# A change to a kernel

A Trainium2 kernel in raw Bass. Each change is traced through the code before it is run; then its result is given, and at the end why.

## The inputs

From the reference program:

~~~python
D_MODEL = 1024
BATCH = 1
SEQ = 256
DEPTH = 1
A_HEADS = 8
A_HEAD_DIM = 64
A_WIDTH = A_HEADS * A_HEAD_DIM
MOBA_BLOCK = 256
MOBA_TOPK = 3
MOBA_QCHUNK = 32
ROPE_THETA = 10000.0
B_HEADS = 4
B_HEAD_DIM = 128
B_WIDTH = B_HEADS * B_HEAD_DIM
MLSTM_CHUNK = 64
CONV_WIDTH = 4
D_FF = ((8 * D_MODEL + 3 * 256 - 1) // (3 * 256)) * 256
NORM_EPS = 1e-6
IN_SIZES = [A_WIDTH, A_WIDTH, A_WIDTH,
            2 * B_WIDTH,
            B_WIDTH, B_WIDTH,
            B_HEADS, B_HEADS,
            D_MODEL, D_MODEL]
IN_WIDTH = sum(IN_SIZES)
IN_SPLITS = [int(s) for s in np.cumsum(IN_SIZES)[:-1]]
DEPTH_2 = 2
CHUNK = 64
HEAD_DIM = 64
N_SELF_HEADS = 12
N_DIFF_HEADS = 6
N_MEM_HEADS = 4
N_MEM = 256
SELF_WIDTH = N_SELF_HEADS * HEAD_DIM
MEM_WIDTH = N_MEM_HEADS * HEAD_DIM
IN_WIDTH_2 = 3 * SELF_WIDTH + MEM_WIDTH
LEFT_CHUNKS = 8
BAND = (LEFT_CHUNKS + 1) * CHUNK
REL_CLIP = 128
N_REL = 2 * REL_CLIP + 1
Q_BLOCK = 128
D_FF_2 = 2816
EPS = 1e-6
NEG_INF = -1e30
N_MIXERS = 2
def setup_inputs(seed=0):
    out = dict(first_inputs(seed))
    for name, value in second_inputs(seed + 1).items():
        if name != "x":
            out[name + "_2"] = value
    return out
def setup_inputs(seed=0):
    import zlib
    import numpy as np
    out = dict(_drawn_inputs(seed))
    spreads = {}
    factors = {'norm_mix_g': 3.149,
     'b_igate': 64.0,
     'mlstm_norm_g': 6.111,
     'norm_ffn_g': 3.304,
     'ffn1_norm_2': 4.41,
     'mix_norm_2': 3.773,
     'mem_norm_2': 8.0,
     'mem_q_norm_2': 8.0,
     'mem_k_norm_2': 8.0,
     'a_q_norm_2': 8.0,
     'a_k_norm_2': 8.0,
     'a_rel_bias_2': 4.225,
     'b_q_norm_2': 8.0,
     'b_k_norm_2': 7.133,
     'b_lambda_k1_2': 5.093,
     'b_lambda_k2_2': 5.672,
     'b_subln_2': 51.632,
     'ffn2_norm_2': 5.145}
    for name, (base, spread) in spreads.items():
        noise = np.random.default_rng([zlib.crc32(name.encode()), seed]).standard_normal(out[name].shape)
        drawn = base * np.exp(spread * noise) if base else spread * noise
        out[name] = __import__('jax').numpy.asarray(drawn.astype(out[name].dtype))
    for name, factor in factors.items():
        out[name] = (out[name] * factor).astype(out[name].dtype)
    return out
~~~

## The kernel

This version passes the check below. Parts that the changes do not touch are left out, as marked.

~~~python
import math
from contextlib import ExitStack
import numpy as np
import concourse.bass as bass
from concourse import mybir
F32 = mybir.dt.float32
F32R = mybir.dt.float32r
I32 = mybir.dt.int32
ACT = mybir.ActivationFunctionType
ALU = mybir.AluOpType
AX_X = mybir.AxisListType.X
P = 128
SEQ = 256
DM = 1024
RT = SEQ // P
# ... lines 16 to 18 left out
AH, AD = 8, 64
# ... lines 20 to 24 left out
SW, MW = SH * HD, MH * HD
# ... lines 26 to 36 left out
MEMU = [96, 178]
# ... lines 38 to 46 left out
TURN_BANKS = {T_MIX: (4, 5, 6, 7), T_Y0: (4, 5, 2, 3), T_M0: (0, 1, 5, 7), T_M1: (0, 1, 5, 7)}
R_WO0, R_FF0, R_F1, R_WO1, R_F2, R_F3, R_WO2, R_F4 = range(8)
FFN_ROWS = [R_FF0, R_F1, R_F2, R_F3, R_F4]
def place(n, r):
    return 2 * n + r
FRS_READY = [1, 3, 4, 5, 6]
ITEMS = [("A", rt, a, -1) for rt in range(RT) for a in range(AH // 2)]
ITEMS += [("M", rt, a, -1) for rt in range(RT) for a in range(BH // 2)]
for _layer, _kinds in enumerate(("RXRR", "DXDD")):
    ITEMS += [(_kind, rt, a, _layer) for _kind in _kinds for rt in range(RT) for a in range(2)]
IT0 = [12, 28]
SOFT = np.cumsum([k != "M" for k, *_ in ITEMS]).tolist()
DIRECT = [layer == 0 for *_, layer in ITEMS]
NORMED = np.cumsum(DIRECT).tolist()
DIFF = np.cumsum([k == "D" for k, *_ in ITEMS]).tolist()
STREAM0 = 18
SLOTS = 60
Z_ORDER = (0, 3, 6, 9, 1, 4, 2, 5, 7, 8)
# ... lines 65 to 74 stand in the diff
Y_TURNS = {40: 0, 43: 1, 54: 2, 57: 3}
Y_OUT = {V_AT[0][4 * g + 3] + 1: g for g in range(4)}
Y_BANKS = (7, 0, 2, 0)
E0 = (2, 12)
SUB = {0: 0, 2: 1, 3: 2}
def tile_free(n):
    return ("cin", n - 5) if 6 <= n < 10 else ("stream", n + 1 if n < 6 else n - 3)
def turn_at(T, c):
# ... lines 83 to 88 stand in the diff
C_SEL = 1184
C_W = 1192
def shape_constants():
    c = np.zeros((P, C_W), np.float32)
    i = np.arange(P)
    c[:, C_ID:C_ID + P] = np.eye(P)
    c[:, C_MA + P:C_MA + 2 * P] = np.where(i[None, :] > i[:, None], MASKED, 0.0)
    c[:, C_TRI:C_TRI + P] = i[:, None] <= i[None, :]
    c[:, C_ONE:C_ONE + P] = 1.0
    half = AD // 2
    inv = np.float32(10000.0) ** (-np.arange(half, dtype=np.float32) / np.float32(half))
    for rt in range(RT):
        ang = ((rt * P + i).astype(np.float32)[:, None] * inv[None, :]).astype(np.float64)
        c[:, C_COS + rt * AD:C_COS + rt * AD + AD] = np.concatenate([np.cos(ang)] * 2, 1)
        c[:, C_SIN + rt * AD:C_SIN + rt * AD + AD] = np.concatenate([-np.sin(ang), np.sin(ang)], 1)
# ... lines 104 to 108 left out
def build(nc, t, out):
# ... lines 110 to 115 left out
    with ExitStack() as ctx:
# ... lines 117 to 123 left out
        xx = sb("xx", [P, KC, 2, SEQ], F32R)
# ... lines 125 to 129 left out
        memT = sb("memT", [P, KC, SEQ])
        work = sb("work", [P, 10752])
        sc = sb("sc", [P, 2, 512])
        pr = sb("pr", [P, 2, 512])
# ... lines 134 to 160 left out
        sums = sb("sums", [P, 2 * len(ITEMS)])
        nmax = sb("nmax", [P, 2 * len(ITEMS)])
        rec = sb("rec", [P, 48])
        cf = sb("cf", [P, 4])
        with nc.sbuf_tensor("first", [P, 2048], F32) as first, nc.sbuf_tensor("turned_a", [P, 2, 4, SEQ], F32R) as turned_a:
            qT, kT = turned_a[:, 0, :, :], turned_a[:, 1, :, :]
        heads_t = sb("heads_t", [P, 16, SEQ], F32R)
        ps = ctx.enter_context(nc.psum_tensor("ps", [P, 8, 512], F32))
# ... lines 169 to 178 left out
        qkb = region(5120, 2 * BH, SEQ)
        sga = region(7168, RT, DM)
        sgb = region(0, RT, DM, of=first)
        cin = region(0, 2 * BH, SEQ, of=first)
# ... lines 183 to 190 left out
        toep = region(6144, SH, SEQ)
        rt1 = region(6144, 512)
        rt2 = region(6656, 512)
        comb = region(9216, 2, SEQ)
        gain_fin = region(0, DM)
        a_lo = (hhi[:, :, :], hlo[:, :, :])
        def halves(v):
            return v.rearrange("p (a b) -> p a b", b=SEQ)
        def merged_at(b):
            v = slice(2 * b, 2 * b + 2)
            if b < 2:
                return xhi[:, v, :], xlo[:, v, :], 4 + b
            return halves(hhi[:, b - 2, :]), halves(hlo[:, b - 2, :]), b
        y_hi_at = (halves(hhi[:, 0, :]), halves(hhi[:, 1, :]), xhi[:, 4:6, :], xhi[:, 6:8, :])
        y_lo_at = (halves(hlo[:, 0, :]), halves(hlo[:, 1, :]), xlo[:, 4:6, :], xlo[:, 6:8, :])
        qmr = small[:, 136:144]
        def head_chunks(g, which, low):
            c = 8 * (g % 2) + (2 if which == "k" else 0) + (4 if low else 0)
            return heads_t[:, c:c + 2, :]
        rbc0, gate_t = memT[:, 0, :], memT[0:16, 2:4, :].rearrange("p a b -> p (a b)")
        rdg0 = memT[:, 1, :].rearrange("p (r c) -> p r c", r=RT)
        sil = pr[:, 0, :]
        hid = sc[:, 0, :]
        gsc = sc[:, 1, :]
        rsc, frs = small[:, 128:130], small[:, 130:132]
        rbc = sq[:, 0, 0:SEQ]
        rdg = sq[:, 1, 0:SEQ].rearrange("p (r c) -> p r c", r=RT)
        ups = pr[:, 1, :]
        def gate_parts(bank):
            return ps[:, bank:bank + 2, 0:SEQ], ps[:, bank:bank + 2, SEQ:2 * SEQ]
        def gain_col(n, c):
            return gcol[:, KC * n + c:KC * n + c + 1]
        ident = cst[:, C_ID:C_ID + P]
        const_full, cst_full, wif_full = sem("const_full"), sem("cst_full"), sem("wif_full")
        ident_full, warm_ready = sem("ident_full"), sem("warm_ready")
        half_full = [sem(f"half_full{u}") for u in range(2)]
        half_hi, half_lo = sem("half_hi"), sem("half_lo")
        x_full = [sem(f"x_full{h}") for h in range(2)]
        raw_full = [sem(f"raw_full{s}") for s in range(3)]
        gain_full = sem("gain_full")
        mem_full, toep_full, rel_full, relx_full = sem("mem_full"), sem("toep_full"), sem("rel_full"), sem("relx_full")
        memT_full, mem_hi, mem_lo, tile_ready = sem("memT_full"), sem("mem_hi"), sem("mem_lo"), sem("tile_ready")
        y_tr, y_hi, y_lo, sub_ready = sem("y_tr"), sem("y_hi"), sem("y_lo"), sem("sub_ready")
        out_full = sem("out_full")
        hi_done, lo_done, unit_used = sem("hi_done"), sem("lo_done"), sem("unit_used")
# ... lines 236 to 251 left out
        sc_ready, sc_read, p_ready, comb_ready = sem("sc_ready"), sem("sc_read"), sem("p_ready"), sem("comb_ready")
        pT_ready, pT_evac, pv_ready, o_evac, pn_ready = sem("pT_ready"), sem("pT_evac"), sem("pv_ready"), sem("o_evac"), sem("pn_ready")
# ... lines 254 to 269 left out
        def _(sp):
            def fill(u, slot, src, a):
                if not isinstance(u, int) or u >= 3:
                    sp.wait_ge(lo_done, u - 2)
                sp.dma_start(raw[:, slot, :].rearrange("p (a b) -> p a b", a=a), src)\
                    .then_inc(raw_full[slot], 16)
            def cols(w, k0, nk, c0, n):
                return w.rearrange("(k p) n -> p k n", p=P)[:, k0:k0 + nk, bass.ds(c0, n)]
# ... lines 278 to 349 left out
        def _(pool):
            def load(dst, src):
                pool.dma_start(dst, src).then_inc(const_full, 16)
# ... lines 353 to 368 left out
            def norm(n):
                for c in [place(n, r) for r in range(RT)]:
                    pool.wait_ge(sq_done, 2 * c + 2)
                    pool.tensor_scalar(ms[:, c:c + 1], ss[:, 2 * c:2 * c + 1], ss[:, 2 * c + 1:2 * c + 2], EPS,
                                       ALU.add, ALU.add)\
# ... lines 374 to 377 left out
            def head_norm(e, n, size):
                pool.wait_ge(hss_ready, e + 1)
                pool.tensor_scalar(hms[:, e % 4, 0:n], hss[:, e % 4, 0:n], 1.0 / size, EPS, ALU.mult, ALU.add)\
# ... lines 381 to 384 left out
            def sub_norm(j):
                pool.wait_ge(sub_sq, j + 1)
                pool.tensor_scalar(gms[:, j, :], gss[:, j, :], 1.0 / (2 * HD), EPS, ALU.mult, ALU.add).then_inc(sub_ms, 1)
                pool.wait_ge(sub_ms, j + 1)
                pool.tensor_tensor(grs[:, j, :], gms[:, j, :], mhalf[:, :].to_broadcast([P, 4]), ALU.pow).then_inc(sub_rs, 1)
            def query_norm(e, r):
                pool.wait_ge(hss_ready, e + 1)
                pool.tensor_scalar(hms[:, e % 4, 0:MH], hss[:, e % 4, 0:MH], 1.0 / HD, EPS, ALU.mult, ALU.add)\
# ... lines 393 to 400 left out
            pool.tensor_scalar(ms[:, 0:2], ss[:, 0:2], EPS, None, ALU.add).then_inc(pool_ms, 2)
# ... lines 402 to 406 left out
            with nc.allow_non_contiguous_dma(reason="small"):
# ... lines 408 to 411 left out
                for n, v in enumerate(col):
# ... lines 413 to 415 left out
            for n, v in enumerate(["b_q_norm_2", "b_k_norm_2"]):
                load(headg[:, n, :], across(t[v][0]))
            for n, v in enumerate(["b_lambda_q1_2", "b_lambda_k1_2", "b_lambda_q2_2", "b_lambda_k2_2"]):
# ... lines 419 to 434 left out
            diagonals = bass.AP(tensor=relx.tensor, offset=0, ap=[[1, P], [512, SH], [1, SEQ]])
# ... lines 436 to 463 left out
        def _(act):
# ... lines 465 to 477 left out
            def square(n, src, r, ready=None):
                for h in range(2):
# ... lines 480 to 483 left out
                    act.activation(xn[:, r, v], src[:, r, v], ACT.Square, scale=DM ** -0.5,
                                   accum_out=ss[:, c:c + 1]).then_inc(sq_done, 1)
            def turned(T, parts=range(4)):
                for b in parts:
                    act.wait_ge(tr_ps, 4 * T + b + 1)
                    bank = TURN_BANKS[T][b]
                    act.activation(xhi[:, 2 * b:2 * b + 2, :], halves(ps[:, bank, :]), ACT.Copy)\
                        .then_inc(xhi_done, 2)
            def turned_gain(T, n, half, part=range(4)):
                for c in [4 * half + i for i in part]:
                    bank, a = turn_at(T, c)
# ... lines 495 to 498 left out
                    act.activation(xhi[:, c, :], ps[:, bank, a:a + SEQ], ACT.Copy, scale=gain_col(n, c))\
                        .then_inc(xhi_done, 1)
            def boundary(T, n, idx, u, sums_of):
                square(sums_of, res, 0, (res_done, 4 * idx))
                turned_gain(T, n, 0)
                hi(u + 1, (u + 1) % 3)
                turned_gain(T, n, 1)
                square(sums_of, res, 1, (res_done, 4 * idx + 2))
                hi(u + 2, (u + 2) % 3)
                if sums_of != n:
                    for r in range(RT):
                        square(n, res, r, (xn_ready, 2 * r))
            def head_square(e, src, n, scale=1.0):
                if e >= 2:
                    act.wait_ge(hss_ready, e - 1)
                act.activation(sq[:, e % 2, 0:n], src, ACT.Square, scale=scale).then_inc(hsq_ready, 1)
            def exps(i):
                kind, r, a, L = ITEMS[i]
                nk = SEQ if kind == "X" else P * (r + 1)
                act.wait_ge(sc_read, i + 1)
                if i >= 2:
                    act.wait_ge(pT_ready, i - 1)
                for e in range(2):
                    ins = act.activation(pr[:, i % 2, 256 * e:256 * e + nk], sc[:, i % 2, 256 * e:256 * e + nk], ACT.Exp,
                                         bias=nmax[:, 2 * i + e:2 * i + e + 1], scale=-1.0,
                                         accum_out=sums[:, 2 * i + e:2 * i + e + 1])
                ins.then_inc(p_ready, 1)
            def evac_pT(i):
                kind, r, a, L = ITEMS[i]
                n = (1 if kind == "D" else 2) * (2 if kind == "X" else r + 1) * P
                bank = 6 if L < 0 else 0
                act.wait_ge(pT_ready, i + 1)
                if i >= 2:
                    act.wait_ge(pv_ready, i - 1)
                act.activation(pT[:, i % 2, 0:n], ps[:, bank, 0:n], ACT.Copy).then_inc(pT_evac, 1)
            def ffn(f, u0, follow):
                j0 = STEPS * f
                def silu(J):
                    act.wait_ge(g_scaled, J + 1)
                    if not isinstance(J, int) or J > 0:
                        act.wait_ge(h_mul, J)
                    act.activation(sil, gsc, ACT.Silu).then_inc(silu_done, 1)
                def gate_copy(J, u, bank=0):
# ... lines 542 to 544 left out
                    act.activation(halves(gsc), gate_parts(bank)[1], ACT.Copy).then_inc(gate_cross, 1)
                def up_copy(J, u):
# ... lines 547 to 549 left out
                    act.activation(halves(ups), gate_parts(2)[1], ACT.Copy).then_inc(up_cross, 1)
# ... lines 551 to 555 left out
                act.activation(rbc, ps[:, 6, 0:SEQ], ACT.Copy).then_inc(rb_ready, 1)
# ... lines 557 to 583 left out
            act.activation(cf[:, 3:4], mhalf[:, :], ACT.Square)
# ... lines 585 to 605 left out
            for u in range(PROJ):
                if u < PROJ - 1:
                    hi(u + 3, u % 3)
                if u == 1:
                    act.wait_ge(gate_dve, 2)
                    act.activation(small[:, 8:16], small[:, 0:8], ACT.Exp, scale=-1.0).then_inc(act_chain, 1)
# ... lines 612 to 621 left out
                if u == 2:
                    act.wait_ge(rb0_ps, 1)
                    act.activation(rbc0, ps[:, 6, 0:SEQ], ACT.Copy).then_inc(rb0_ready, 1)
# ... lines 625 to 630 left out
                if u == 6:
                    act.wait_ge(gate_dve, 7)
                    for r in range(RT):
                        for h in range(BH):
                            v = lw[:, h, 0:P] if r == 0 else lw[:, h, P:3 * P]
                            act.activation(v, v, ACT.Exp, bias=small[:, 40 + 4 * r + h:41 + 4 * r + h])
                    act.activation(small[:, 56:64], small[:, 48:56], ACT.Exp, scale=-1.0).then_inc(lw_exp, 1)
# ... lines 638 to 643 left out
                if u == 7:
                    act.wait_ge(lam_in, 2)
                    act.activation(lam[:, 2:4], lam[:, 0:2], ACT.Exp).then_inc(lam_out, 1)
# ... lines 647 to 670 left out
            for m in range(2):
                for b in range(2 * m, 2 * m + 2):
                    act.wait_ge(merged_ps, b + 1)
                    dst, _, bank = merged_at(b)
                    act.activation(dst, halves(ps[:, bank, :]), ACT.Copy).then_inc(merged_hi, 1)
# ... lines 676 to 688 left out
            for L in range(2):
                ffn(1 + 2 * L, FFU[1 + 2 * L], 2)
                u, e0, i0, base = MEMU[L], E0[L], IT0[L], STREAM0 + 12 * L
                T, n, idx = T_M0 + 3 * L, N_M0 + 3 * L, R_F1 + 3 * L
                def tile_out(k):
# ... lines 694 to 700 left out
                    row, src = rstd[:, c:c + 1], ps[:, DENSE_BANKS[k], :]
                    if s < 5:
                        v = slice(0, MW) if s == 0 else slice(256, 512) if s == 2 else slice(0, 512)
                        head_square(e0 + k, src[:, v], v.stop - v.start, row)
                    dst = kv[:, r, :] if s == 0 else z2[:, r, 512 * s - 512:512 * s]
                    act.activation(dst, src, ACT.Copy, scale=row).then_inc(stream_evac, 1)
# ... lines 707 to 722 left out
                for h in range(SLOTS):
                    if L == 0 and h in Y_OUT:
                        g = Y_OUT[h]
                        act.wait_ge(pv_ready, i0 + 4 * g + 4)
                        act.activation(y_hi_at[g], halves(ps[:, 1, :]), ACT.Copy).then_inc(y_hi, 1)
                    for i in items_at(S_AT[L], h - 1):
                        exps(i0 + i)
# ... lines 730 to 735 left out
                    for i in items_at(T_AT[L], h):
                        evac_pT(i0 + i)
                    if h < 48 and h % 8 in (5, 7):
                        tile_out(2 * (h // 8) + (h % 8 == 7))
                    if L == 1 and h - 1 in (V_AT[1][3], V_AT[1][11], V_AT[1][15]):
                        g = V_AT[1].index(h - 1) // 4
# ... lines 742 to 751 left out
                    if L == 1 and h in Y_TURNS:
                        g = Y_TURNS[h]
                        act.wait_ge(y_tr, g + 1)
                        act.activation(y_hi_at[g], halves(ps[:, Y_BANKS[g], :]), ACT.Copy,
# ... lines 756 to 763 left out
        def _(dve):
# ... lines 765 to 778 left out
            def scaled(n, src, dst, r):
# ... lines 780 to 783 left out
                for h in range(2):
                    v = slice(512 * h, 512 * h + 512)
                    dve.scalar_tensor_tensor(out=dst[:, r, v], in0=src[:, r, v], scalar=rstd[:, c:c + 1],
                                             in1=gain_fin[:, v], op0=ALU.mult, op1=ALU.mult)\
                        .then_inc(xn_ready, 1)
            def turned(T, parts=range(4)):
                for b in parts:
                    dve.wait_ge(xhi_done, KC * T + 2 * b + 2)
                    v = slice(2 * b, 2 * b + 2)
                    bank = TURN_BANKS[T][b]
                    dve.tensor_tensor(xlo[:, v, :], halves(ps[:, bank, :]), xhi[:, v, :], ALU.subtract)\
                        .then_inc(xlo_done, 2)
            def head_sum(e, n, size):
# ... lines 797 to 799 left out
                src = sq[:, e % 2, 0:n * size]
                dve.tensor_reduce(hss[:, e % 4, 0:n], src.rearrange("p (h d) -> p h d", d=size), AX_X, ALU.add)\
# ... lines 802 to 805 left out
            def turned_gain(T, n, half, part=range(4)):
                for c in [4 * half + i for i in part]:
                    bank, a = turn_at(T, c)
                    dve.wait_ge(xhi_done, KC * T + c + 1)
                    dve.scalar_tensor_tensor(out=xlo[:, c, :], in0=ps[:, bank, a:a + SEQ], scalar=gain_col(n, c),
# ... lines 811 to 826 left out
            def residual(idx, u_last, factor, r, banks=(4, 6), parts=range(2)):
                for h in parts:
# ... lines 829 to 833 left out
                    dve.scalar_tensor_tensor(out=res[:, r, v], in0=ps[:, banks[r] + h, :], scalar=factor,
                                             in1=res[:, r, v], op0=ALU.mult, op1=ALU.add).then_inc(res_done, 1)
            def rotate(v, h, cos, sin, t1, t2):
# ... lines 837 to 843 left out
                                       ALU.mult))
                return dve.tensor_tensor(v, t1[:, 0:n], t2[:, 0:n], ALU.add)
            def rotate_pair(v, r):
                cos = ropes[:, 0, r, :, :].unsqueeze(2).to_broadcast([P, 2, 4, HD])
                dve.tensor_tensor(rt1.rearrange("p (n h d) -> p n h d", n=2, h=4), v.rearrange("p (n h d) -> p n h d", n=2, h=4),
                                  cos, ALU.mult)
                swapped = v.rearrange("p (n h two d) -> p n h two d", n=2, h=4, two=2)[:, :, :, ::-1, :]
                sin = ropes[:, 1, r, :, :].rearrange("p n (two d) -> p n two d", two=2).unsqueeze(2)
                ins = dve.tensor_tensor(rt2.rearrange("p (n h two d) -> p n h two d", n=2, h=4, two=2), swapped,
                                        sin.to_broadcast([P, 2, 4, 2, HD // 2]), ALU.mult)
                link(ins)
                return dve.tensor_tensor(v, rt1, rt2, ALU.add)
            def blocks(v):
                return v.rearrange("p (a b) -> p a b", b=P)
            def scores(i):
# ... lines 859 to 866 stand in the diff
                        dve.wait_ge(lw_exp, 1)
                    for e in range(2):
                        h = 2 * a + e
                        v = lw[:, h, off:off + nk]
                        ins = dve.tensor_tensor_reduce(out=v, in0=ps[:, bank + e, 0:nk], in1=v, scale=BD ** -0.5,
                                                       scalar=0.0, op0=ALU.mult, op1=ALU.add,
                                                       accum_out=small[:, 64 + 4 * r + h:65 + 4 * r + h])
                    ins.then_inc(sc_read, 1)
                    return
                if i >= 2:
                    dve.wait_ge(p_ready, SOFT[i - 2])
                if kind == "D":
                    n = E0[L] + 2 * {0: 1, 2: 3, 3: 4}[(i - IT0[L]) // 4] + r
                    dve.wait_ge(hrs_ready, n + 1)
                for e in range(2):
                    if kind == "R":
                        mask = toep[:, 4 * max((i - IT0[L]) // 4 - 1, 0) + 2 * a + e, ::-1][:, SEQ - nk:SEQ]
                    elif kind != "X":
                        c = (C_MA if kind == "A" else C_MB) + SEQ - nk
                        mask = cst[:, c:c + nk]
                    scale = hrs[:, n % 12, 2 * a + e:2 * a + e + 1] if kind == "D" else -1.0
                    if kind == "X":
                        dve.wait_ge(hrs_ready, E0[L] + 4 + r + 1)
                        zero = cst[:, C_MA:C_MA + P].unsqueeze(1).to_broadcast([P, 2, P])
                        ins = dve.tensor_tensor_reduce(out=blocks(sc[:, i % 2, 256 * e:256 * e + nk]), in0=zero,
                                                       in1=blocks(s[:, e, :]),
                                                       scale=qmr[:, MH * r + 2 * a + e:MH * r + 2 * a + e + 1],
                                                       scalar=3.0e38, op0=ALU.add, op1=ALU.min,
                                                       accum_out=nmax[:, 2 * i + e:2 * i + e + 1])
                        continue
                    ins = dve.tensor_tensor_reduce(out=sc[:, i % 2, 256 * e:256 * e + nk], in0=s[:, e, :], in1=mask,
                                                   scale=scale, scalar=3.0e38, op0=ALU.add, op1=ALU.min,
                                                   accum_out=nmax[:, 2 * i + e:2 * i + e + 1])
                ins.then_inc(sc_read, 1)
            def normalise(i):
                kind, r, a, L = ITEMS[i]
                nk = SEQ if kind == "X" else P * (r + 1)
                total = sums[:, 2 * i:2 * i + 2]
                v = halves(pr[:, i % 2, :])[:, :, 0:nk]
                dve.wait_ge(p_ready, SOFT[i])
                link(dve.reciprocal(total, total))
                dve.tensor_tensor(v, v, total.unsqueeze(2).to_broadcast([P, 2, nk]), ALU.mult).then_inc(pn_ready, 1)
            def combine(i):
                kind, r, a, L = ITEMS[i]
                if kind != "D":
                    return
                nk = P * (r + 1)
                c, k = comb[:, i % 2, 0:nk], 2 * (i % 2)
                dve.wait_ge(p_ready, SOFT[i])
                link(dve.reciprocal(cf[:, k:k + 1], sums[:, 2 * i + 1:2 * i + 2]))
                link(dve.scalar_tensor_tensor(out=cf[:, k + 1:k + 2], in0=sums[:, 2 * i:2 * i + 1], scalar=lam[:, 4:5],
                                              in1=cf[:, k:k + 1], op0=ALU.mult, op1=ALU.mult))
                dve.wait_ge(pT_ready, i - 1)
                dve.scalar_tensor_tensor(out=c, in0=pr[:, i % 2, 256:256 + nk], scalar=cf[:, k + 1:k + 2],
                                         in1=pr[:, i % 2, 0:nk], op0=ALU.mult, op1=ALU.add).then_inc(comb_ready, 1)
            def ffn(f, u0, follow):
                j0 = STEPS * f
                def gate_add(J, bank=0):
                    dve.wait_ge(gate_cross, J + 1)
                    dve.tensor_tensor(halves(gsc), gate_parts(bank)[0], halves(gsc), ALU.add).then_inc(gate_sum, 1)
                def gate_scaled(J):
                    dve.wait_ge(gate_sum, J + 1)
                    dve.tensor_tensor(halves(gsc), halves(gsc), rbc.unsqueeze(1).to_broadcast([P, 2, SEQ]), ALU.mult)\
                        .then_inc(g_scaled, 1)
                def up_add(J):
                    dve.wait_ge(up_cross, J + 1)
                    dve.tensor_tensor(halves(ups), gate_parts(2)[0], halves(ups), ALU.add).then_inc(up_sum, 1)
                def hidden(J):
                    dve.wait_ge(up_sum, J + 1)
                    dve.wait_ge(silu_done, J + 1)
                    if not isinstance(J, int) or J > 0:
                        dve.wait_ge(h_ready, J)
                    dve.tensor_tensor(hid, sil, ups, ALU.mult).then_inc(h_mul, 1)
# ... lines 940 to 979 left out
            dve.memset(pr[:, 0, 0:P], 0.0).then_inc(warm_ready, 1)
# ... lines 981 to 992 left out
            dve.tensor_tensor_reduce(out=xn[:, 1, :], in0=res[:, 1, :], in1=res[:, 1, :], scale=1.0 / DM, scalar=0.0,
                                     op0=ALU.mult, op1=ALU.add, accum_out=ss[:, 1:2]).then_inc(sq_done, 2)
# ... lines 995 to 1007 left out
            def conv(j):
# ... lines 1009 to 1011 left out
                for d in range(1, CONV):
                    c = 8 * (CONV - 1 - d) + j
                    ins = dve.scalar_tensor_tensor(out=o[:, d:SEQ], in0=x[:, 0:SEQ - d], scalar=cw[:, c:c + 1],
                                                   in1=o[:, d:SEQ], op0=ALU.mult, op1=ALU.add)
# ... lines 1016 to 1018 left out
            for u in range(PROJ):
# ... lines 1020 to 1028 left out
                if u in (5, 6):
                    for b in range(2):
                        n = 2 * (u - 5) + b
                        dve.wait_ge(qk_sb, n + 1)
                        src = (qT, kT)[u - 5][:, 2 * b:2 * b + 2, :].rearrange("p a b -> p (a b)")
                        dve.scalar_tensor_tensor(out=a_lo[u - 5][:, b, :], in0=ps[:, 4 + n, :],
                                                 scalar=SCALE if u == 5 else 1.0, in1=src,
# ... lines 1036 to 1040 left out
                if QKB <= u < VB:
# ... lines 1042 to 1044 left out
                    dve.tensor_tensor(cin[:, 2 * j:2 * j + 2, :], halves(ps[:, (6 + j) % 4, :]),
                                      rbc0.unsqueeze(1).to_broadcast([P, 2, SEQ]), ALU.mult).then_inc(cin_done, 1)
                if u == 0:
# ... lines 1048 to 1050 left out
                    for r in range(RT):
                        ins = dve.scalar_tensor_tensor(out=gates[:, r, :], in0=ps[:, 4, 8 * r:8 * r + 8],
                                                       scalar=rstd[:, r:r + 1], in1=bif[:, :], op0=ALU.mult, op1=ALU.add)
# ... lines 1054 to 1065 left out
                if u == 4:
                    dve.wait_ge(gate_ps, 5)
                    tri = cst[:, C_MA + P:C_MA + 2 * P].unsqueeze(1).to_broadcast([P, 2, P])
                    for b in range(2):
                        a = ps[:, 6 + b, :].rearrange("p (h s) -> p h s", h=2)
                        w = lw[:, 2 * b:2 * b + 2, :]
                        dve.tensor_tensor(w[:, :, 0:P], a[:, :, 0:P], tri, ALU.add)
                        dve.tensor_copy(w[:, :, P:2 * P], a[:, :, 0:P])
                        ins = dve.tensor_tensor(w[:, :, 2 * P:3 * P], a[:, :, P:2 * P], tri, ALU.add)
# ... lines 1075 to 1079 left out
                    dve.tensor_tensor(small[:, 48:56], small[:, 88:96], small[:, 112:120], ALU.add)\
# ... lines 1081 to 1133 left out
                if u == 7:
# ... lines 1135 to 1139 left out
                    for n in range(2):
                        dve.tensor_tensor_reduce(out=lamv[:, 2 * n, :], in0=lamv[:, 2 * n, :], in1=lamv[:, 2 * n + 1, :],
                                                 scale=1.0, scalar=0.0, op0=ALU.mult, op1=ALU.add,
# ... lines 1143 to 1151 left out
                    dve.tensor_scalar(trig[:, 1, :], ang, 1 / TWO_PI, 0.0, ALU.mult, ALU.add)
                    link(dve.tensor_scalar(trig[:, 2, :], ang, 1 / TWO_PI, 0.25, ALU.mult, ALU.add))
                    link(dve.tensor_scalar(trig[:, 1:3, :], trig[:, 1:3, :], ROUND, -ROUND, ALU.add, ALU.add))
                    for n in range(2):
                        src = ang
                        for part in (PI_1, PI_2, PI_3):
                            link(dve.scalar_tensor_tensor(out=trig[:, 3 + n, :], in0=trig[:, 1 + n, :], scalar=-part,
                                                          in1=src, op0=ALU.mult, op1=ALU.add))
                            src = trig[:, 3 + n, :]
                    link(dve.tensor_scalar(trig[:, 4, :], trig[:, 4, :], math.pi / 2, None, ALU.add))
# ... lines 1162 to 1164 left out
                if u == 8:
                    dve.wait_ge(lam_out, 1)
                    link(dve.tensor_tensor(lam[:, 5:6], lam[:, 3:4], lam[:, 2:3], ALU.subtract))
                    dve.tensor_scalar(lam[:, 4:5], lam[:, 5:6], -LAM_INIT, None, ALU.add)
# ... lines 1169 to 1183 left out
            def merge(half, r):
# ... lines 1185 to 1187 left out
                dve.tensor_tensor(sc[:, r, :], ps[:, PROJ_BANKS[2 * half] + r, :], sga[:, r, v], ALU.mult)
                link(dve.tensor_tensor(pr[:, r, :], ps[:, PROJ_BANKS[2 * half + 1] + r, :], sgb[:, r, v], ALU.mult))
                dve.tensor_tensor(sc[:, r, :], sc[:, r, :], pr[:, r, :], ALU.add).then_inc(merged_sum, 1)
            def merged_rest(b):
                dve.wait_ge(merged_hi, b + 1)
                h, l, bank = merged_at(b)
                dve.tensor_tensor(l, halves(ps[:, bank, :]), h, ALU.subtract).then_inc(merged_lo, 1)
# ... lines 1195 to 1212 left out
            for L in range(2):
                ffn(1 + 2 * L, FFU[1 + 2 * L], 2)
                u, e0, i0, base = MEMU[L], E0[L], IT0[L], STREAM0 + 12 * L
# ... lines 1216 to 1222 left out
                def heads_rest(h):
# ... lines 1224 to 1227 left out
                    dve.scalar_tensor_tensor(out=head_chunks(g, which, True), in0=ps[:, 7, :].rearrange("p (a b) -> p a b", b=SEQ),
# ... lines 1229 to 1231 left out
                def y_rest(g):
                    dve.wait_ge(y_hi, 4 * L + g + 1)
                    dve.scalar_tensor_tensor(out=y_lo_at[g], in0=halves(ps[:, Y_BANKS[g] if L else 1, :]),
# ... lines 1235 to 1249 left out
                def group_out(g):
                    i, c = i0 + 4 * g, 16 + 8 * (g % 2)
                    heads, size = (2, 2 * HD) if ITEMS[i][0] == "D" else (4, HD)
# ... lines 1253 to 1255 left out
                    dve.wait_ge(p_ready, SOFT[i + 3])
# ... lines 1257 to 1277 left out
                for h in range(SLOTS):
                    if h in (4, 8):
                        turned_gain(T, n, h // 8)
                    if L == 0 and h == S_AT[0][0]:
                        dve.wait_ge(toep_ready, 1)
                    if L == 1 and h - 2 in S_AT[1][0:4]:
                        combine(i0 + S_AT[1].index(h - 2))
                    if h - 1 in HEAD_TURNS:
                        heads_rest(h - 1)
                    if 0 <= h - 1 < 40 and (h - 1) % 8 in (5, 7):
                        k = 2 * ((h - 1) // 8) + ((h - 1) % 8 == 7)
                        head_sum(e0 + k, MH if k // 2 in (0, 2) else 8, HD)
                    if L == 1:
                        for g in (0, 2, 3):
                            if h == V_AT[1][4 * g + 3] + 3:
                                differential_norm(g)
                    for r, d in enumerate((9, 10)):
                        if h >= d and (h - d) % 8 == 0 and (h - d) // 8 in (0, 1, 3, 4):
                            head_scale(2 * ((h - d) // 8) + r)
                    if L == 1 and h - 1 in Y_TURNS:
# ... lines 1298 to 1307 stand in the diff
                            group_out(i // 4)
                    if L == 1 and h - 1 in S_AT[1][8:]:
                        combine(i0 + S_AT[1].index(h - 1))
                    if L == 1 and (h - 1) // 8 in (1, 3, 4) and (h - 1) % 8 in (5, 7):
                        rotated(2 * ((h - 1) // 8) + ((h - 1) % 8 == 7))
                    if h >= 2 and (h + 6) % 4 < 2:
                        lo_half(u + (h + 6) // 4, (h + 6) % 4)
                boundary(T_F2 + 3 * L, N_F2 + 3 * L, R_WO1 + 3 * L, WO[1 + L] + 3, None, FFU[2 + 2 * L])
                if L == 0:
                    ffn(2, FFU[2], 2)
                    boundary(T_F3, N_F3, R_F2, FFU[2] + 32, 2, FFU[3])
                else:
                    ffn(4, FFU[4], 1)
                    dve.wait_ge(frs_ready, FRS_READY[4])
                    for r in range(RT):
                        residual(R_F4, FFU[4] + 32, frs[:, r:r + 1], r)
        @block.tensor
        def _(pe):
# ... lines 1326 to 1331 left out
            def x(k, a=0, n=SEQ):
                return xhi[:, k, a:a + n], xlo[:, k, a:a + n]
            def turn_part(T, b, src):
                for c in (2 * b, 2 * b + 1):
                    for r in range(RT):
                        a = 256 * (c % 2) + P * r
                        ins = pe.transpose(ps[:, TURN_BANKS[T][b], a:a + P], src[:, r, P * c:P * c + P], ident)
                ins.then_inc(tr_ps, 1)
            def turn_rows(T, r, parts, done):
                pe.wait_ge(res_done, done)
                for b in parts:
                    first = 4 * (b // 2) + b % 2
                    for c in (first, first + 2):
                        bank, a = turn_at(T, c)
                        a += P * r
                        ins = pe.transpose(ps[:, bank, a:a + P], res[:, r, P * c:P * c + P], ident)
                    if r == RT - 1:
                        ins.then_inc(tr_ps, 1)
            def against_both(bank, slot, n, k, start):
                both = xx[:, k, :, :].rearrange("p a b -> p (a b)")
                return pe.matmul(ps[:, bank + n, :], whi[:, slot, 256 * k + P * n:256 * k + P * n + P], both,
                                 start=start, stop=False)
            def against_first(bank, slot, n, k, stop):
                return pe.matmul(ps[:, bank + n, 0:SEQ], wlo[:, slot, 256 * k + P * n:256 * k + P * n + P], xhi[:, k, :],
# ... lines 1356 to 1369 left out
            def column_unit(u, slot, bank):
                pe.wait_ge(hi_done, u + 1)
                for n in range(2):
                    for k in range(KC):
                        against_both(bank, slot, n, k, k == 0)
                pe.wait_ge(lo_done, u + 1)
                for n in range(2):
                    for k in range(KC):
                        ins = against_first(bank, slot, n, k, k == KC - 1)
# ... lines 1379 to 1385 left out
            def narrow(u, slot, bank, T=None):
                pe.wait_ge(lo_done, u + 1)
                for n in range(2):
                    for k in range(KC):
                        if T is not None and n == 0:
                            pe.wait_ge(xlo_done, KC * T + k + 1)
                        ins = three(ps[:, bank, 256 * n:256 * n + 256], w(slot, 256 * k + P * n, P), x(k),
# ... lines 1393 to 1468 left out
                gate_up(j0 + 10, u0 + 29, (u0 + 29) % 3)
                if f in (1, 3):
                    down_step(j0 + 9, u0 + 31, (u0 + 31) % 3, 1)
                    last_one(u0 + 32, (4, 6), hidden(0), (h_ready, j0 + 11))
                else:
                    last_two(u0 + 31, (4, 6), (hidden(1), hidden(0)), [(h_ready, j0 + 10), (h_ready, j0 + 11)],
                             next_T, FFN_ROWS[f])
            def item_scores(i):
                kind, r, a, L = ITEMS[i]
                nk = SEQ if kind == "X" else P * (r + 1)
                if L < 0 and i > 0:
                    pe.wait_ge(sc_read, i)
                if L >= 0:
                    j = i - IT0[L]
# ... lines 1483 to 1494 stand in the diff
                        continue
                    v = slice(HD * e, HD * e + HD)
                    if kind == "A":
                        q, k = qT[v, a, P * r:P * r + P], kT[v, a, 0:nk]
                        ql = a_lo[0][v, a // 2, 256 * (a % 2) + P * r:256 * (a % 2) + P * r + P]
                        kl = a_lo[1][v, a // 2, 256 * (a % 2):256 * (a % 2) + nk]
                    else:
                        q, ql = [head_chunks(g, "q", low)[v, a, P * r:P * r + P] for low in (False, True)]
                        k, kl = [head_chunks(g, "k", low)[v, a, 0:nk] for low in (False, True)]
                    ins = three(o, (q, ql), (k, kl), True, True)
                ins.then_inc(sc_ready, 1)
            def item_turn(i):
                kind, r, a, L = ITEMS[i]
                nb = 2 if kind == "X" else r + 1
                if kind == "M":
                    pe.wait_ge(sc_read, i + 1)
                elif kind == "D":
                    pe.wait_ge(comb_ready, DIFF[i])
                elif DIRECT[i]:
                    pe.wait_ge(pn_ready, NORMED[i])
                else:
                    pe.wait_ge(p_ready, SOFT[i])
                bank = 6 if L < 0 else 0
                if i > 0:
                    pe.wait_ge(pT_evac, i)
                if L == 1 and i - IT0[L] == 8:
                    pe.wait_ge(y_lo, 4 * L + 2)
                for e in range(1 if kind == "D" else 2):
                    for b in range(nb):
                        if kind == "M":
                            src = lw[:, 2 * a + e, P * (r + b):P * (r + b) + P]
                        elif kind == "D":
                            src = comb[:, i % 2, P * b:P * b + P]
                        else:
                            src = pr[:, i % 2, 256 * e + P * b:256 * e + P * b + P]
                        c = P * (e * nb + b)
                        ins = pe.transpose(ps[:, bank, c:c + P], src, ident)
                ins.then_inc(pT_ready, 1)
            def item_pv(i):
                kind, r, a, L = ITEMS[i]
                nb = 2 if kind == "X" else r + 1
                pe.wait_ge(pT_evac, i + 1)
                if i in (4, 8):
                    pe.wait_ge(o_evac, i // 4)
                if i == 10:
                    pe.wait_ge(mh_ready, 1)
                if L >= 0:
                    g, base = (i - IT0[L]) // 4, STREAM0 + 12 * L
                    if g != 1:
                        pe.wait_ge(stream_evac, base + (5 if g == 0 else 11) + r)
                    if g > 0 and (i - IT0[L]) % 4 == 0:
                        if L == 0:
# ... lines 1547 to 1563 left out
                for e in range(1 if kind == "D" else 2):
                    h = a if kind == "D" else 2 * a + e
                    size = P if kind in "MD" else HD
                    bank, col = (7, size * h) if L < 0 else (1, 256 * r + size * h)
                    for b in range(nb):
# ... lines 1569 to 1575 left out
                        ins = pe.matmul(ps[:, bank, col:col + size], pT[:, i % 2, c:c + P], v,
                                        start=(b == 0), stop=(b == nb - 1))
                ins.then_inc(pv_ready, 1)
            def idle(n):
                for _ in range(n):
                    pe.matmul(ps[:, 0, 0:P], pr[:, 0, 0:P], pr[:, 0, 0:P], start=True, stop=True)
            pe.wait_ge(warm_ready, 1)
            idle(8)
            def turn_x(half):
                pe.wait_ge(x_full[half], 16 * RT)
                for b in (2 * half, 2 * half + 1):
                    for c in (2 * half + b, 2 * half + b + 2):
                        bank, a = turn_at(T_MIX, c)
                        for r in range(RT):
                            ins = pe.transpose(ps[:, bank, a + P * r:a + P * r + P], res[:, r, P * c:P * c + P], ident)
# ... lines 1591 to 1618 left out
            for u in range(PROJ):
# ... lines 1620 to 1642 left out
                if u == 1:
# ... lines 1644 to 1647 left out
                    for r in range(RT):
                        for part in range(2):
                            a = SEQ * part + P * r
# ... lines 1651 to 1704 left out
            def merged_turn(half):
                pe.wait_ge(merged_sum, 2 * half + 2)
                for b in (2 * half, 2 * half + 1):
                    for c in range(2):
                        for r in range(RT):
                            a = 256 * c + P * r
                            cc = 2 * (b % 2) + c
                            ins = pe.transpose(ps[:, merged_at(b)[2], a:a + P], sc[:, r, P * cc:P * cc + P], ident)
# ... lines 1713 to 1746 left out
            for L in range(2):
                ffn(1 + 2 * L, FFU[1 + 2 * L], T_F1 + 3 * L, R_FF0 if L == 0 else R_F2)
                u, base, i0, T, idx = MEMU[L], STREAM0 + 12 * L, IT0[L], T_M0 + 3 * L, R_F1 + 3 * L
# ... lines 1750 to 1786 left out
                def turn_heads(h):
# ... lines 1788 to 1798 left out
                    src = kv[:, :, 0:MW] if c0 is None else z2[:, :, c0:c0 + 256]
                    for c in range(2):
                        for r in range(RT):
                            a = 256 * c + P * r
                            ins = pe.transpose(ps[:, 7, a:a + P], src[:, r, P * c:P * c + P], ident)
                    ins.then_inc(tr_heads, 1)
                def turn_product(g):
# ... lines 1806 to 1811 left out
                    if g == 2:
                        pe.wait_ge(sc_read, i0 + 16)
# ... lines 1814 to 1819 left out
                for h in range(SLOTS):
# ... lines 1821 to 1826 left out
                    for i in items_at(S_AT[L], h):
                        item_scores(i0 + i)
                    for i in items_at(V_AT[L], h):
                        item_pv(i0 + i)
                    for i in items_at(T_AT[L], h):
                        item_turn(i0 + i)
# ... lines 1833 to 1844 left out
def kernel(**inputs):
# ... lines 1846 to 1852 left out
    for L in range(2):
# ... lines 1854 to 1859 left out
    given["mem_t"] = np.asarray(inputs["mem_2"])[0].reshape(SEQ, KC, P).transpose(2, 1, 0)
# ... lines 1861 to 1864 left out
    out = nc.dram_tensor("out", (1, SEQ, DM), F32, kind="ExternalOutput").ap()
# ... lines 1866 to 1868 left out
~~~

## The check

Each version is built for the chip and then run in the instruction-level simulator with its race detector on. The run must end, and the outputs must be finite and agree with the reference within bounds. A version can fail by a data race, a semaphore race, a deadlock, NaN or inf, wrong values, a read of memory that it has not written, or a refusal by the build. The simulator fills memory that was never written with NaN and refuses most reads of bytes that still belong to an earlier tile.

## Change 1, to the kernel above

~~~diff
--- before.py
+++ after.py
@@ -65,10 +65,12 @@
 Z_Q, Z_K, Z_V = (0, 768, 1024, 1536), (256, None, 1280, 1792), (512, None, 2048, 2304)
 OUT_ROWS = (0, 3, 1, 2)
 DENSE_BANKS = (2, 3, 6, 4, 5, 6, 4, 5, 6, 4, 5, 6)
-S_AT = (25, 27, 29, 31, 33, 35, 37, 39, 43, 44, 46, 47, 48, 49, 50, 51)
-S_AT = (S_AT, S_AT)
-T_AT = [tuple(h + (3 if i < (8, 4)[L] else 2) for i, h in enumerate(S_AT[L])) for L in range(2)]
-V_AT = (tuple(h + (2 if i >= 12 else 1) for i, h in enumerate(T_AT[0])), tuple(h + 1 for h in T_AT[1]))
+S_AT = ((25, 25, 30, 30, 35, 35, 40, 40, 43, 43, 46, 46, 48, 48, 51, 51),
+        (25, 27, 29, 31, 33, 35, 37, 39, 43, 44, 46, 47, 48, 49, 50, 51))
+T_AT = ((28, 29, 33, 34, 38, 39, 43, 44, 46, 47, 49, 50, 51, 52, 54, 55),
+        tuple(h + (3 if i < 4 else 2) for i, h in enumerate(S_AT[1])))
+V_AT = ((30, 30, 35, 35, 40, 40, 45, 45, 48, 48, 51, 51, 53, 53, 56, 56), tuple(h + 1 for h in T_AT[1]))
+PAIRED = (True, False)
 HEAD_TURNS = {16: (1, "k"), 21: (0, "k"), 23: (0, "q"), 26: (1, "q"), 36: (2, "k"), 38: (2, "q"), 44: (3, "k"), 46: (3, "q")}
 HEAD_COUNT = {h: n for n, h in enumerate(sorted(HEAD_TURNS))}
 HEADS_THERE = (3, 4, 6, 8)
@@ -83,6 +85,9 @@
     return TURN_BANKS.get(T, range(4))[2 * (c // 4) + c % 2], SEQ * (c % 4 // 2)
 def items_at(slots, h):
     return [i for i, at in enumerate(slots) if at == h]
+def s_place(i):
+    L = ITEMS[i][3]
+    return (SEQ * (i % 2), i - i % 2 + 2) if L >= 0 and PAIRED[L] else (0, i + 1)
 def s_bank(i):
     return 4 if ITEMS[i][3] < 0 else 2
 C_ID, C_MA, C_TRI, C_ONE, C_COS, C_SIN, C_MB, C_INV = 0, 128, 384, 512, 640, 768, 896, 1152
@@ -859,8 +864,8 @@
                 kind, r, a, L = ITEMS[i]
                 nk = SEQ if kind == "X" else P * (r + 1)
                 bank = s_bank(i)
-                s = ps[:, bank:bank + 2, 0:nk]
-                dve.wait_ge(sc_ready, i + 1)
+                s = ps[:, bank:bank + 2, s_place(i)[0]:s_place(i)[0] + nk]
+                dve.wait_ge(sc_ready, s_place(i)[1])
                 if kind == "M":
                     off = P if r else 0
                     if i == 8:
@@ -1298,10 +1303,11 @@
                         y_rest(Y_TURNS[h - 1])
                     if L == 0 and h in Y_OUT:
                         y_rest(Y_OUT[h])
+                    if L == 0:
+                        for i in items_at(T_AT[0], h + 1):
+                            normalise(i0 + i)
                     for i in items_at(S_AT[L], h):
                         scores(i0 + i)
-                    if L == 0 and h - 1 in S_AT[0]:
-                        normalise(i0 + S_AT[0].index(h - 1))
                     if L == 1 and h in V_AT[1]:
                         i = items_at(V_AT[1], h)[-1]
                         if i % 4 == 3:
@@ -1483,12 +1489,12 @@
                     g = j // 4
                     if j % 4 == 0:
                         pe.wait_ge(heads_lo, 8 * L + HEADS_THERE[g])
-                    if j >= 1:
+                    if j >= 1 and not (PAIRED[L] and i % 2):
                         pe.wait_ge(sc_read, i)
                 if i == 8:
                     pe.wait_ge(qkb_ready, 1)
                 for e in range(2):
-                    o = ps[:, s_bank(i) + e, 0:nk]
+                    o = ps[:, s_bank(i) + e, s_place(i)[0]:s_place(i)[0] + nk]
                     if kind == "M":
                         lhs, rhs = qkb[:, 2 * a + e, P * r:P * r + P], qkb[:, BH + 2 * a + e, 0:nk]
                         ins = pe.matmul(o, lhs, rhs, start=True, stop=True)
~~~

### Trace

1. The hunks in order.
   - Hunk 1: layer 0 gets its own S_AT, T_AT and V_AT, with score slots in pairs, and a new `PAIRED`. These place `item_scores`, `scores`, `exps`, `normalise`, `item_turn`, `evac_pT` and `item_pv`, and also Y_OUT.
   - Hunk 2: `s_place` gives a column (0 or 256) and an sc_ready target.
   - Hunk 3: DVE reads PSUM banks 2 and 3 at that column, waiting on sc_ready for the pair.
   - Hunk 4: `normalise` moves ahead of `scores` in a slot and is keyed to T_AT[0] == h + 1.
   - Hunk 5: PE skips the sc_read wait for odd items and writes at the s_place column.

2. Indices. IT0[0] = 12, so layer 0 owns items 12..27.
   - S: 12,13 at 25; 14,15 at 30; 16,17 at 35; 18,19 at 40; 20,21 at 43; 22,23 at 46; 24,25 at 48; 26,27 at 51.
   - T: 28, 29, 33, 34, 38, 39, 43, 44, 46, 47, 49, 50, 51, 52, 54, 55 for items 12..27.
   - V: pairs at 30, 35, 40, 45, 48, 51, 53, 56.

   Each tuple has 16 entries. ITEMS runs a = 0, 1 innermost, so a pair (even i, i+1) shares kind and r.

3. Does the pair fit its banks? `SEQ * (i % 2)` plus nk, at most 256, ends at 512 fp32 columns, which is one 2 KiB bank. Head e uses bank 2 + e, so item 12 has columns 0.. and item 13 columns 256... of banks 2 and 3. Items with L < 0 keep (0, i+1), and layer 1 does too. The operand shapes are unchanged.

4. Does item 13's `start=True` damage item 12? The Trainium skill's PSUM page says a first matmul clears has_written bits over the bank and leaves the data. Item 12's group is closed (`three(..., True, True)`) before item 13's begins on the in-order PE, so nothing is still accumulating there.

5. Can DVE read bank 2 while PE writes item 13 into it? `dve.wait_ge(sc_ready, s_place(i)[1])` gives 12 - 0 + 2 = 14 for item 12 and 13 - 1 + 2 = 14 for item 13. Both reads come after both writes. For the next pair, PE at item 14 waits sc_read 14, so scores 12 and 13 have finished; item 15 skips the wait but follows item 14 on PE. For the last pair, item 26 waits sc_read 26, and DVE waits sc_ready 28. No access overlaps here.

6. Is the score buffer `sc[:, i % 2]` safe? `scores(i)` waits `p_ready` at SOFT[i-2], so exps(i-2) is done. For items 12 and 13 these are SOFT[10] = SOFT[11] = 8, met by the A items. The wait stays in place.

7. Does normalise find its probabilities? Item 12 is normalised at DVE slot 27, after Act's exps in slot 26. Item 19 is normalised at 43, ahead of scores 20 and 21 in that slot; exps 19 is at 41. Item 25 is normalised at 51, with exps 25 placed at Act slot 49. `normalise` waits `p_ready` SOFT[i], and `item_turn` waits `pn_ready` NORMED[i], so the moved block carries its handshakes.

8. Question: do Act's waits in `exps` still look backward? The code has `if i >= 2: act.wait_ge(pT_ready, i - 1)`, meaning item i-2 must have been transposed out of `pr[:, i % 2]`. Act runs exps in slot S + 1, ahead of `evac_pT` for T == h in the same slot. PE's `item_turn(i)` has `pe.wait_ge(pT_evac, i)`, so items 0..i-1 must have been evacuated. Only `evac_pT` is shown incrementing pT_evac, on Act.
   - First trips: exps 12, 13 at Act 26 need turns 10 and 11, which precede layer 0. exps 14, 15 at Act 31 need turns 12 (28) and 13 (29); turn 13 needs evac 12, at Act 28. These precede slot 31 on Act.
   - Middle trip: exps 20, 21 at Act 44 need turns 18 (PE 43) and 19 (PE 44). Turn 19 needs pT_evac 19, from evac 18 at Act 43, and pn for 19 at DVE 43. Both lie before exps 21 on their queues, so PE can proceed.
   - Next: exps 22, 23 at Act 47 need turns 20 (46) and 21 (47). Turn 21 needs evac 20, at Act 46, which is ahead.

9. The trip at Act slot 49 runs exps 24 and 25.
   - exps 24 waits pT_ready 23, i.e. turn 22 at PE 49. That needs evac 21 (Act 47) and pn for 22 (DVE 48), whose exps ran at Act 47. It is met.
   - exps 25 waits pT_ready 24, i.e. turn 23, at PE slot 50.
   - turn 23 waits pT_evac 23, which needs evac 22.
   - evac 22 has T = 49, so Act issues it in slot 49, after `for i in items_at(S_AT[L], h - 1): exps(i0 + i)`, hence behind exps 25.

   The cycle is Act exps 25 → PE turn 23 → Act evac 22 → Act exps 25. Act's queue is a strict FIFO by the Trainium skill's PSUM page, and a blocked wait holds everything behind it.

10. Could something break it? The counters use global indices: pT_ready rises once per `item_turn` and pT_evac once per `evac_pT`, so after 22 evacuations (items 0..21) pT_evac is 22, not 23, and pT_ready stops at 23 after turn 22. Lines 730 to 735 lie between the exps loop and the evac loop and are not printed, but the printed evac_pT loop still stands after them. The previous schedule did not close this loop: item 25 had S = 49, exps at 50, while item 22 had T = 48. The diff leaves the `exps` wait alone, so the cycle stands.

11. The last pair, briefly: exps 26, 27 at Act 52 need turns 24 (51) and 25 (52); turn 25 needs evac 24, at Act 51. No cycle exists there. Evacuations against PV: evac 24 at Act 51 waits pv of 22, issued at PE 51 ahead of turn 24; evac 26 at 54 waits pv 24 at PE 53. Those are ordered.

12. Y_OUT becomes slots 36, 46, 52 and 57, all below SLOTS = 60. At Act 36 the wait is pv_ready 16, from PE 35; at Act 46 it is 20, from PE 45. Neither looks forward. The score waits on heads_lo also stay behind their turns: the last, 8, needs the heads_rest of slot 47, and S for item 24 is at 48. The PV handshakes in lines 1547 to 1563 are not printed.

13. Weighing: the shared banks and paired sc_ready waits are sound on the printed lines. The cycle in steps 9 and 10 is fixed by program order and semaphore counts, so every schedule meets it, in layer 0 before item 25's exponentials. No race or wrong value is seen earlier. The forecast is a deadlock: Act, PE and then DVE (normalise 25 waiting for p_ready) stop for good.

Verdict before the run: it deadlocks (chance of passing: 4 in 100).

### Result

The version deadlocked.

~~~text
DeadlockException: Deadlock detected!
simulate(): machine quiescent with 60 timeline(s) still parked — deadlock:
  core 0 I-1684: parked on SemWait { wait: SyncWait { sync_type: semaphore, id: 180, ant_name: Some("pT_ready"), wait_mode: sem_ge_imm, wait_value: Some(24), wait_reg: None }, receive_overhead_ns: 8 }
  core 0 I-312: parked on SemWait { wait: SyncWait { sync_type: semaphore, id: 129, ant_name: Some("lo_done"), wait_mode: sem_ge_imm, wait_value: Some(111), wait_reg: None }, receive_overhead_ns: 0 }
  core 0 I-3484: parked on SemWait { wait: SyncWait { sync_type: semaphore, id: 128, ant_name: Some("hi_done"), wait_mode: sem_ge_imm, wait_value: Some(111), wait_reg: None }, receive_overhead_ns: 7 }
  core 0 I-7282: parked on SemWait { wait: SyncWait { sync_type: semaphore, id: 181, ant_name: Some("pT_evac"), wait_mode: sem_ge_imm, wait_value: Some(23), wait_reg: None }, receive_overhead_ns: 29 }
[cut]
~~~

## Trying a fix

Step 9 found this fault. The parked `pT_ready` 24 is the wait of `exps(25)` on Act, and `pT_evac` 23 is that of `item_turn(23)` on PE. `evac_pT(22)`, due at T = 49, stands behind the former. The rest of the message is cut.

~~~diff
--- before.py
+++ after.py
@@ -68,5 +68,5 @@
 S_AT = ((25, 25, 30, 30, 35, 35, 40, 40, 43, 43, 46, 46, 48, 48, 51, 51),
         (25, 27, 29, 31, 33, 35, 37, 39, 43, 44, 46, 47, 48, 49, 50, 51))
-T_AT = ((28, 29, 33, 34, 38, 39, 43, 44, 46, 47, 49, 50, 51, 52, 54, 55),
+T_AT = ((28, 29, 33, 34, 38, 39, 43, 44, 46, 47, 48, 49, 51, 52, 54, 55),
         tuple(h + (3 if i < 4 else 2) for i, h in enumerate(S_AT[1])))
 V_AT = ((30, 30, 35, 35, 40, 40, 45, 45, 48, 48, 51, 51, 53, 53, 56, 56), tuple(h + 1 for h in T_AT[1]))
~~~

Act now issues `evac_pT(22)` in slot 48, before `exps(25)` in 49, so turn 23 at PE 49 can run. Evacuation 22 needs PV 20 at PE 48, ahead of turn 22. `normalise(22)` at DVE 47 needs only exponentials from Act 47, which need turn 20. The other trips look backward. The pairs and PV slots stay. The risk lies in left-out bank handshakes and in later faults that the deadlock hid. Chance of passing: 84 in 100.

The patched version passed the check.

The run confirms that the patched schedule completes, without a race and within bounds; the patched version was not run on a chip. Moving the turns, evacuations and normalisations of items 22 and 23 one slot earlier cures the cycle, adds no wait and keeps the paired scores. It gives up slack: `normalise(22)` now stands in DVE slot 47, the slot of its exponentials on Act. The same walk over the other printed pairs shows no second place to mend.

## Why change 1 failed

The deciding rule comes from the code's queue order and the Trainium skill's PSUM page: ScalarE's queue is strict FIFO, so a wait on it cannot depend on work issued later in that queue. In the kernel before change 1, item 25's exponentials came in slot 50 and item 22's evacuation in slot 48.

A chip would hang too, since order and counts are fixed by the program (not run).

The trace in hindsight. The forecast was right. Step 9 decided it, with step 10's counts.

One item is false, likely: step 13's "DVE (normalise 25 waiting for p_ready)". DVE reaches slot 50 first, where `lo_half(u + (h + 6) // 4, (h + 6) % 4)` gives unit 96 + 14 = 110. That unit's high part would be counted by hi_done 111, a wait that the message lists. normalise 25 stands in slot 51. The body of lo_half is left out, and the message names no engine.

Step 10 set lines 730 to 735 aside as not printed; the first run shows that they did not break the loop. Step 12 left the unprinted PV handshakes open; the patched version got through them in the simulator.

To carry over. When software-pipelined slots are moved or regrouped, recheck each backward wait of every item, the second of a pair included: on an in-order engine queue, the increments it depends on, through other engines, must not come from work issued later on that same queue.
